# A change to a kernel

A Trainium2 kernel in raw Bass. Each change is traced through the code before it is run; then its result is given, and at the end why.

## The inputs

From the reference program:

~~~python
D_MODEL = 1024
BATCH = 1
SEQ = 1024
DEPTH = 1
DEC_BATCH = 1
DEC_SEQ = 32
PAST_LEN = 256
CHUNK = 64
HEAD_DIM = 64
N_HEADS_FOX = D_MODEL // (2 * HEAD_DIM)
N_HEADS_SWA = D_MODEL // (2 * HEAD_DIM)
N_KV_SWA = 2
GQA_GROUP = N_HEADS_SWA // N_KV_SWA
WINDOW = 128
WIN_CHUNKS = WINDOW // CHUNK
BAND = (WIN_CHUNKS + 1) * CHUNK
Q_BLOCK = 128
NUM_BUCKETS = 32
MAX_DISTANCE = 128
D_FOX = N_HEADS_FOX * HEAD_DIM
D_SWA_Q = N_HEADS_SWA * HEAD_DIM
D_SWA_KV = N_KV_SWA * HEAD_DIM
D_MIX = D_FOX + D_SWA_Q
N_IN = 3 * D_FOX + N_HEADS_FOX + D_SWA_Q + 2 * D_SWA_KV
SPLIT_POINTS = (D_FOX, 2 * D_FOX, 3 * D_FOX, 3 * D_FOX + N_HEADS_FOX,
                3 * D_FOX + N_HEADS_FOX + D_SWA_Q,
                3 * D_FOX + N_HEADS_FOX + D_SWA_Q + D_SWA_KV)
D_FF = -(-8 * D_MODEL // (3 * 256)) * 256
ATTN_SCALE = HEAD_DIM ** -0.5
RMS_EPS = 1e-6
FORGET_BIAS_MEAN = 2.0
NEG_INF = -1e30
kernel_name = "hymba_fox_swa_streaming_step"
_drawn_inputs = setup_inputs
def setup_inputs(seed: int = 0) -> dict:
    key = jax.random.key(seed)
    ks = jax.random.split(key, 20)
    nrm = lambda k, shape, scale: jax.random.normal(k, shape, jnp.float32) * scale
    swa_len = min(WINDOW, PAST_LEN)
    return {
        "x_prompt": nrm(ks[0], (BATCH, SEQ, D_MODEL), 1.0),
        "x_sample": nrm(ks[1], (DEC_BATCH, DEC_SEQ, D_MODEL), 1.0),
        "cache_fox_k": nrm(ks[2], (DEPTH, DEC_BATCH, PAST_LEN, N_HEADS_FOX, HEAD_DIM), 1.0),
        "cache_fox_v": nrm(ks[3], (DEPTH, DEC_BATCH, PAST_LEN, N_HEADS_FOX, HEAD_DIM), 1.0),
        "cache_fox_logf": jax.nn.log_sigmoid(FORGET_BIAS_MEAN + nrm(ks[4], (DEPTH, DEC_BATCH, PAST_LEN, N_HEADS_FOX), 1.0)),
        "cache_swa_k": nrm(ks[5], (DEPTH, DEC_BATCH, swa_len, N_KV_SWA, HEAD_DIM), 1.0),
        "cache_swa_v": nrm(ks[6], (DEPTH, DEC_BATCH, swa_len, N_KV_SWA, HEAD_DIM), 1.0),
        "rel_bias": nrm(ks[7], (NUM_BUCKETS, N_HEADS_SWA), 0.5),
        "g_attn": 1.0 + nrm(ks[8], (DEPTH, D_MODEL), 0.02),
        "w_in": nrm(ks[9], (DEPTH, D_MODEL, N_IN), D_MODEL ** -0.5),
        "b_forget": FORGET_BIAS_MEAN + nrm(ks[10], (DEPTH, N_HEADS_FOX), 0.1),
        "sinks": nrm(ks[11], (DEPTH, N_HEADS_SWA), 0.5),
        "g_out_a": 1.0 + nrm(ks[12], (DEPTH, D_FOX), 0.02),
        "g_out_b": 1.0 + nrm(ks[13], (DEPTH, D_SWA_Q), 0.02),
        "w_out": nrm(ks[14], (DEPTH, D_MIX, D_MODEL), D_MIX ** -0.5),
        "g_ffn": 1.0 + nrm(ks[15], (DEPTH, D_MODEL), 0.02),
        "w_gate": nrm(ks[16], (DEPTH, D_MODEL, D_FF), D_MODEL ** -0.5),
        "w_up": nrm(ks[17], (DEPTH, D_MODEL, D_FF), D_MODEL ** -0.5),
        "w_down": nrm(ks[18], (DEPTH, D_FF, D_MODEL), D_FF ** -0.5),
        "g_final": 1.0 + nrm(ks[19], (D_MODEL,), 0.02),
    }
def setup_inputs(seed=0):
    import zlib
    import numpy as np
    out = dict(_drawn_inputs(seed))
    spreads = {}
    factors = {'sinks': 8.0, 'g_out_a': 5.353, 'g_out_b': 5.293, 'g_ffn': 5.109, 'g_final': 2.833}
    for name, (base, spread) in spreads.items():
        noise = np.random.default_rng([zlib.crc32(name.encode()), seed]).standard_normal(out[name].shape)
        drawn = base * np.exp(spread * noise) if base else spread * noise
        out[name] = __import__('jax').numpy.asarray(drawn.astype(out[name].dtype))
    for name, factor in factors.items():
        out[name] = (out[name] * factor).astype(out[name].dtype)
    return out
~~~

## The kernel

This version passes the check below. Parts that the changes do not touch are left out, as marked.

~~~python
import numpy as np
from contextlib import ExitStack
import concourse.bass as bass
from concourse import mybir
F32 = mybir.dt.float32
F32R = mybir.dt.float32r
BF16 = mybir.dt.bfloat16
ALU = mybir.AluOpType
ACT = mybir.ActivationFunctionType
P = 128
D = 1024
KB = D // P
# ... lines 13 to 19 left out
NH = 8
PAIRS = NH // 2
FF = 2816
NF = FF // P
SETS = 2 * NF
# ... lines 25 to 100 left out
def make_schedule():
    at, tasks, held, done = {}, [], [], {}
    fill, out_fill, rows_b = [0], [0], [0]
    def add(place, kind, *args):
        at.setdefault(place, []).append((kind, args))
    def task(place, kind, *args):
# ... lines 107 to 113 left out
        add(place, "task", n)
    def minima(place, kind, *args):
        held.append(((kind, *args), (0, 1)))
        add(place, kind, *args)
    def project(place, steps):
        while steps and fill[0] < 8 * 3 * NW:
            x, k = divmod(fill[0], 8)
            n = min(steps, 8 - k)
            add(place, "fill", x, k, k + n)
# ... lines 123 to 126 left out
    def out_project(place, steps):
        while steps:
            at_, k = divmod(out_fill[0], 4)
            n = min(steps, 4 - k)
            add(place, "op", at_ // 2, at_ % 2, k, k + n)
# ... lines 132 to 272 left out
A11, A12, A22 = (0, 0), (0, 4), (1, 4)
SUM_OF = {2: 0, 3: 1, 4: 2, 5: 3}
SUM_DONE = {2: 2, 3: 3, 4: 1, 5: 4}
# ... lines 276 to 283 left out
GROUPS = [x for n in range(2, SETS - 1) for x in unit_groups(n)]
LAST0 = len(GROUPS)
GROUPS += [(n, q, j) for j in (1, 0) for n in (SETS - 1, SETS, SETS + 1) for q in range(4)]
# ... lines 287 to 291 left out
def weight_items(g, place):
# ... lines 293 to 295 left out
    return [x for x in ((e, e + 1), (e + 2,), (e + 3, e + 4), (e + 5, e + 6))[place] if x < 7 * SETS]
# ... lines 297 to 303 left out
    uses, bank_of, before = [], {}, {}
# ... lines 305 to 312 left out
        before[kind, x] = next((y[:2] for y in reversed(uses[:k]) if y[2] == b), None)
    return bank_of, before
DOWN_BANK, DOWN_BEFORE = down_banks()
def build(nc, x_p, x_s, ck_fox, cv_fox, cl_fox, ck_swa, cv_swa, rel_bias, g_attn, w_in, b_forget, sinks,
# ... lines 317 to 332 left out
    with ExitStack() as ctx:
# ... lines 334 to 375 left out
        (u_hi, u_lo), reg2 = lay(reg1, ("u_hi", [P, KB, TOK], F32R), ("u_lo", [P, KB, TOK], F32R))
# ... lines 377 to 431 left out
        fraw = (fraw0, fraw1)
# ... lines 433 to 460 left out
        sums = (sums_0, sums_1)
# ... lines 462 to 468 left out
        bf_col = small[:, 138:139]
        sink_in = small[:, 140:140 + NH]
        ss2_col, rt2_col, ri2_col = small[:, 0:9], small[:, 18:27], small[:, 36:45]
        mw_col = [small[:, 148 + 4 * n:152 + 4 * n] for n in range(2)]
        dw_col = [small[:, 156 + 4 * n:160 + 4 * n] for n in range(2)]
        es_col = [small[:, 164 + 4 * n:168 + 4 * n] for n in range(4)]
        rw_col = small[:, 180:184]
        mx_col = small[:, 184:200]
        my_col = small[:, 200:202]
        rx_col = small[:, 202:206]
        gw_col = small[:, 206:206 + KB]
        ssb_col, rtb_col, rib_col = ss_col[:, 9:18], rt_col[:, 9:18], ri_col[:, 9:18]
        ps = ctx.enter_context(nc.psum_tensor("ps", [P, 8, 512], F32))
        def bank(b, n=512):
            return ps[:, b, 0:n]
        def bank_view(b, m, start, *dims):
            return bass.AP(ps[0:m, b, :].tensor, ps[0:m, b, start:512].offset, [ps[0:m, b, :].ap[0], *dims])
        names = """xin0 xin1 xin2 gain_in gw_in g_final_in a_sq a_rt a_ri a_xn a_t a_hi a_lo const_p const_d eps misc_in
            win_in ck_in cv_in raw_in0 raw_in1 raw_in2 wf_in cw_hi cw_lo g_pe ev_act ev_dve fv_out pr_pe pr_act pr_dve
            f_mm f_ev f_t f_chain f_act f_bt f_c c_out c_in band_ps band_sb band_out band_in bias_ready
            st0 st1 st_misc
            w_s w_add w_e w_pl w_m w_ttr w_tm w_es w_pv w_ot w_den og_w0 og_w1
            x_s x_e x_pl x_m x_ttr x_tm x_pv x_ot x_den x_og ones
            o_in0 o_in1 o_in2 o_in3 o_in4 o_in5 o_in6 o_in7 o_in8
# ... lines 493 to 499 stand in the diff
        block = ctx.enter_context(nc.Block())
        def out_rows(t):
            return oq[0:rows_of(t), t, :] if t < 4 else oa[0:rows_of(t), t - 4, :]
        def rows_b(t):
            return ob[(TILES + t) % 2], f"ob_in{(TILES + t) % 2}", 16 * ((TILES + t) // 2 + 1)
        def chunk_of(t):
            return t // 3
        def tiles_of(c):
            return 3 * (c + 1)
        def window(w):
            u = next(n for n in range(NWU) if WB0[n + 1] > w)
            return u, *WU[u], w_blocks(WU[u][1])[w - WB0[u]]
        def window_done(w):
            return window(w)[0] + 1
        def fox_chunk(i, c):
            return 3 * i + c
        def segs_until(i, c):
            return NSEG * i + (4, 12, 13)[c]
        def turned_in(t):
            return (4, 5) if t % 2 == 0 and t < TILES - 1 else (6, 7)
        def staged(p, k, j):
            n = HALF_OF[p]
            return (st_a, st_b)[p][:, 4 * k:4 * k + 4, j * n:j * n + n]
        U_FROM = ((0, 0), (1, 0), (0, 0), (0, 1), (0, 1), (1, 1), (1, 0))
        U_SUMS = (0, 0, 2, 1, 4, 0, 3)
        def weight_block(g, i):
            if i in SUM_OF:
                return sums[g % 2][:, SUM_OF[i], :, :]
            mat, k = (A11, A12)[i] if i < 2 else A22
            return fraw[g % 2][:, mat, k:k + 4, :]
        def down_weight(n):
            return dw_last if n == SETS else dw[0 if n > SETS else n % 2]
# ... lines 532 to 536 left out
        def _(pe):
# ... lines 538 to 541 left out
            def project_steps(c, wh, wl, b, k0=0, k1=KB, m=P):
                c0, n = CHUNKS[c]
                for k in range(k0, k1):
                    mm = product(ps[0:m, b, 0:n], wh[:, k, :], wl[:, k, :],
                                 u_hi[:, k, c0:c0 + n], u_lo[:, k, c0:c0 + n], k == 0, k == KB - 1)
# ... lines 547 to 904 left out
            def bank_read(g, i):
                if i == 0:
                    return S["f_x"], g + 1
                if i == 3:
                    return S["f_p7"], 2 * g + 2
                return S["f_add"], 5 * g + {1: 1, 2: 2, 4: 3, 5: 4, 6: 5}[i]
            def ffn_product(g, i):
                p = pass_of(g)
                n, e = HALF_OF[p], 7 * g + i
                pe.wait_ge(S["fw_lo"], e + 1)
                if g % NF == 0:
                    pe.wait_ge(S["u_lo"], 7 * p + U_ORDER.index(i) + 1)
# ... lines 917 to 926 left out
                mm.then_inc(S["f_pe"], 1)
            def down_bank_free(kind, k):
                pe.wait_ge(S["y_add" if kind == "group" else "e_r"], k + 1)
            def down_group(n, q, j):
# ... lines 931 to 933 left out
                pe.wait_ge(S["f_hl"], 4 * pg + 4)
# ... lines 935 to 963 left out
            for g in range(SETS):
# ... lines 965 to 988 left out
        def _(act):
# ... lines 990 to 1179 left out
            for t in range(TILES + 1):
# ... lines 1181 to 1189 left out
                if t >= 1:
                    p_ = 4 + 2 * ((t - 1) % 2)
                    columns_hi(t - 1, (p_, p_ + 1), "a_t", 2 * (t - 1), u_hi, (t - 1) * P, "a_hi")
# ... lines 1193 to 1270 left out
                   .then_inc(S["c_sq2"], 1)
                act.wait_ge(S["c_sq2"], t + 1)
                root(rt2_col[0:m, t:t + 1], ss2_col[0:m, t:t + 1], D).then_inc(S["c_rt2"], 1)
            def residual_columns(t):
                m = rows_of(t)
                b = turned_in(t)[0]
                dst, c0 = (st_a, t * P) if t < 4 else (st_b, t * P - TOK0[1])
                for j in range(2):
                    act.wait_ge(S["c_t3"], 2 * t + j + 1)
                    if t == 4 and j == 0:
                        act.wait_ge(S["op_mm"], 2 * TILES)
                    act.activation(dst[:, 4 * j:4 * j + 4, c0:c0 + m], bank(b + j, 4 * m).rearrange("p (k m) -> p k m", k=4),
                                   ACT.Copy).then_inc(S["c_st"], 1)
            def mixed_columns(t):
                m = rows_of(t)
                act.wait_ge(S["c_t1"], t)
                if t >= 2:
                    act.wait_ge(S["c_op"], 2 * (t - 1))
                else:
                    act.wait_ge(S["op_mm"], 2 * TILES)
                act.activation(m_hi[(t + 1) % 2][:, :, 0:m], bank(t % 2, 4 * m).rearrange("p (k m) -> p k m", k=4), ACT.Copy)\
                   .then_inc(S["c_hi1"], 1)
            def weight_hi_ffn(e):
                g, i = divmod(e, 7)
# ... lines 1295 to 1301 stand in the diff
                    act.wait_ge(S["f_pe"], e - SLOTS + 1)
                elif e >= 5:
                    act.wait_ge(S["c_op"], 2 * TILES)
                else:
                    act.wait_ge(S["op_mm"], 2 * TILES)
                act.activation(fw[e % SLOTS][:, 0, :, :], weight_block(g, i), ACT.Copy).then_inc(S["fw_hi"], 1)
            def input_hi(p, i):
                n = HALF_OF[p]
                act.wait_ge(S["c_st"], 2 * (4, TILES)[p])
                if U_SUMS[i]:
                    act.wait_ge(S["u_sum"], 4 * p + U_SUMS[i])
                if p:
                    act.wait_ge(S["f_pe"], 7 * (NF - 1) + i + 1)
                else:
                    act.wait_ge(S["c_t1"], 3)
                act.activation(fu[i][0][:, :, 0:n], staged(p, *U_FROM[i]), ACT.Copy).then_inc(S["u_hi"], 1)
            def down_hi(n):
                if not 2 <= n <= SETS + 1:
                    return
                act.wait_ge(S["dw_in"], 16 * (n - 1))
                if n >= 4:
                    act.wait_ge(*((S["f_pe"], 7 * (SETS - 1) + 3) if n == SETS else (S["d_pe"], groups_before(min(n - 1, SETS - 1)))))
                else:
                    act.wait_ge(S["c_op"], 2 * TILES)
# ... lines 1326 to 1328 left out
            def copy_out(g):
                n = HALF_OF[pass_of(g)]
                act.wait_ge(S["f_pe"], 7 * g + 1)
                if g >= 1:
                    act.wait_ge(S["f_add"], 5 * (g - 1) + 2)
                act.activation(x1[:, 0:n], bank(7 * g % SPARE, n), ACT.Copy).then_inc(S["f_x"], 1)
            def silu(g, j):
                n = HALF_OF[pass_of(g)]
                act.wait_ge(S["f_add"], 5 * g + (1, 4)[j])
                part = sg[g % 2][:, j, 0:n]
                act.activation(part, part, ACT.Silu).then_inc(S["f_sg"], 1)
            def hidden_hi(g, j):
                n, pg = HALF_OF[pass_of(g)], g // 2
                act.wait_ge(S["f_gu"], 2 * g + (2 if j == 0 else 1))
                if pg >= 2:
                    act.wait_ge(S["d_pe"], groups_before(2 * pg))
                act.activation(h_hi[pg % 2][:, g % 2, j * n:(j + 1) * n], sg[g % 2][:, j, 0:n], ACT.Copy).then_inc(S["f_hh"], 1)
# ... lines 1346 to 1370 left out
            for g in range(SETS):
# ... lines 1372 to 1405 left out
            down_hi(SETS)
            silu(SETS - 1, 1)
            for j in (1, 0):
                hidden_hi(SETS - 1, j)
            down_hi(SETS + 1)
            for t in ROWS[4:]:
                m, one = rows_of(t), slice(t, t + 1)
                out_squares(t)
                act.wait_ge(S["e_sq"], ROW_AT[t] + 1)
                root(rt_col[0:m, one], ss_col[0:m, one], D).then_inc(S["e_rt"], 1)
        @block.vector
        def _(dve):
            def split_lo(n, src, hi, lo):
                dve.wait_ge(S["cw_hi"], n + 1)
                dve.tensor_tensor(lo, src, hi.bitcast(F32), ALU.subtract).then_inc(S["cw_lo"], 1)
            def columns_lo(t, banks, hi_done, count, hi, lo, tok, done):
                m = rows_of(t)
                for j in range(2):
                    dve.wait_ge(S[hi_done], count + j + 1)
                    dve.tensor_tensor(lo[:, 4 * j:4 * j + 4, tok:tok + m],
                                      bank(banks[j], 4 * m).rearrange("p (k m) -> p k m", k=4),
                                      hi[:, 4 * j:4 * j + 4, tok:tok + m].bitcast(F32), ALU.subtract)\
# ... lines 1428 to 1435 left out
            def chunk_out(x):
# ... lines 1437 to 1440 left out
                if w == W_SK:
                    dve.tensor_tensor(ks_lo[:, cols], bank(b, cn), ks_hi[:, cols].bitcast(F32), ALU.subtract)\
                       .then_inc(S["pr_dve"], 1)
                elif w >= 6 and w % 3 == 0:
                    i = (w - 6) // 3
                    dve.tensor_tensor(k_lo[i % 2][:, cols], bank(b, cn), k_hi[i % 2][:, cols].bitcast(F32), ALU.subtract)\
                       .then_inc(S["pr_dve"], 1)
                else:
# ... lines 1449 to 1454 left out
                    dve.scalar_tensor_tensor(out=lo, in0=bank(b, cn), scalar=-SCALE, in1=hi.bitcast(F32),
                                             op0=ALU.mult, op1=ALU.subtract).then_inc(S["pr_dve"], 1)
            def task(n):
                kind, a = TASKS[n]
                b = 4 + BANK_OF["task", n]
                if kind == "ck":
                    dve.wait_ge(S["ev_act"], act_done(n))
                    dve.tensor_tensor(ks_lo[:, TOK:TOK + WIN], bank(b, P), ks_hi[:, TOK:TOK + WIN].bitcast(F32), ALU.subtract)
                    dve.tensor_tensor(vs_lo[:, 9, 0:3:2, :], win_v[:].rearrange("p (h d) -> p h d", h=2),
                                      vs_hi[:, 9, 0:3:2, :].bitcast(F32), ALU.subtract).then_inc(S["ev_dve"], 1)
                elif kind in ("sv", "fv"):
# ... lines 1466 to 1472 left out
                    if kind == "fv" and t0 == 8:
                        dve.tensor_tensor(lo[:, 9:11, 0:3:2, :], cache_v[:].rearrange("p n (h d) -> p n h d", h=2),
                                          hi[:, 9:11, 0:3:2, :].bitcast(F32), ALU.subtract)
                    dve.tensor_tensor(lo[0:m, t0:t0 + count, 0:3:2, :],
                                      rows.rearrange("p n (h d) -> p n h d", h=2),
                                      hi[0:m, t0:t0 + count, 0:3:2, :].bitcast(F32), ALU.subtract).then_inc(S["ev_dve"], 1)
                elif kind == "tb":
                    m = rows_of(a[0] % TILES)
                    dve.wait_ge(S["ev_act"], act_done(n))
                    dve.tensor_tensor(m_lo[a[0] % 2][:, :, 0:m], bank(b, 4 * m).rearrange("p (k m) -> p k m", k=4),
                                      m_hi[a[0] % 2][:, :, 0:m].bitcast(F32), ALU.subtract).then_inc(S["ev_dve"], 1)
                elif kind == "fc":
                    i = a[0]
                    dve.wait_ge(S["ev_act"], act_done(n))
                    dve.tensor_tensor(k_lo[i % 2][:, TOK:CW_WIDTH], bank(b, PAST), k_hi[i % 2][:, TOK:CW_WIDTH].bitcast(F32),
                                      ALU.subtract).then_inc(S["ev_dve"], 1)
# ... lines 1489 to 1494 left out
                elif kind == "otw":
# ... lines 1496 to 1500 left out
                    two = rw_col[0:m].rearrange("p (k x) -> p k x", k=2)
                    dve.tensor_tensor(two, bank_view(b, m, HD, [192, 2], [P, 2]),
                                      es_col[u % 4][0:m].rearrange("p (x k) -> p k x", k=2), ALU.add).then_inc(S["w_den"], 1)
# ... lines 1504 to 1525 left out
            def window_minima(u):
# ... lines 1527 to 1534 left out
                for x in range(2):
                    for kv in range(2):
                        h = 4 * kv + 2 * half + x
                        s = ps[0:m, 4 + kv, x * 2 * P:x * 2 * P + nk]
                        dve.tensor_tensor_reduce(s, s, bias[0:m, h, at:at + nk], 1.0, nsink[0:m, h:h + 1], ALU.add, ALU.min,
                                                 mw_col[u % 2][0:m, 2 * x + kv:2 * x + kv + 1]).then_inc(S["w_ttr"], 1)
            def window_add(w):
# ... lines 1542 to 1547 left out
                for kv in range(2):
                    dve.wait_ge(S["w_s"], 2 * w + kv + 1)
                    dve.tensor_tensor(sp_w[2 * (w % 2) + kv][0:rows, 0:2 * m].rearrange("p (x q) -> p x q", x=2),
                                      ps[0:rows, 2 + kv, 0:2 * m].rearrange("p (x q) -> p x q", x=2),
                                      bias_t[0:rows, tbl, kv, 2 * half:2 * half + 2, 0:m], ALU.add).then_inc(S["w_add"], 1)
            def fox_minima(i, g):
# ... lines 1554 to 1562 left out
                for h in range(2):
# ... lines 1564 to 1569 left out
                    dve.tensor_tensor_reduce(s, s, cb[0:m, h, k0:k0 + nk], 1.0, part if chained else 3.0e38,
                                             ALU.add, ALU.min, final if last else part).then_inc(S["x_ttr"], 1)
            def out_added(t, half):
# ... lines 1573 to 1578 left out
                dve.scalar_tensor_tensor(out=xb[t % 2][0:m, cols], in0=ps[0:m, half, :], scalar=rib_col[0:m, t:t + 1],
                                         in1=xb[t % 2][0:m, cols], op0=ALU.mult, op1=ALU.add).then_inc(S["op_ev"], 1)
# ... lines 1581 to 1603 left out
            for t in range(TILES + 1):
                if t < TILES:
                    m = rows_of(t)
                    one = slice(t, t + 1)
                    inverse(rt_col[0:m, one], ri_col[0:m, one], "a_rt", t + 1, "a_ri")
                    if t >= 2:
                        dve.wait_ge(S["a_t"], 2 * (t - 1))
                    dve.scalar_tensor_tensor(out=xn[t % 2][0:m], in0=xt[t % 3][0:m], scalar=ri_col[0:m, one],
# ... lines 1612 to 1616 left out
                if t >= 1:
                    p_ = 4 + 2 * ((t - 1) % 2)
                    columns_lo(t - 1, (p_, p_ + 1), "a_hi", 2 * (t - 1), u_hi, u_lo, (t - 1) * P, "a_lo")
# ... lines 1620 to 1637 left out
            chain(dve.tensor_scalar(w_, e_, 1.0, None, ALU.add))
            chain(dve.tensor_scalar(d_, w_, -1.0, None, ALU.add))
# ... lines 1640 to 1645 left out
            chain(dve.tensor_tensor(one_w, one_w, d_, ALU.add))
            chain(dve.tensor_tensor(lft[:].rearrange("p t h -> p (t h)"), neg, one_w, ALU.subtract))
            items("pre", 1)
            items("pre", 2)
            one = one_col[0:NH]
            dve.wait_ge(S["const_p"], 3)
            dve.wait_ge(S["f_bt"], 1)
            dve.tensor_tensor_scan(crow[:, 0:SEQ], one.to_broadcast([NH, SEQ]),
                                   ps[0:NH, 6:8, :].rearrange("p b n -> p (b n)"), 0.0, ALU.mult, ALU.add)\
               .then_inc(S["f_c"], 1)
            dve.tensor_tensor_scan(crow[:, TOK:CW_WIDTH], one.to_broadcast([NH, PAST]), ps[0:NH, 3, DEC:DEC + PAST],
                                   0.0, ALU.mult, ALU.add).then_inc(S["f_c"], 1)
            dve.wait_ge(S["f_c"], 2)
            dve.tensor_tensor_scan(crow[:, SEQ:TOK], one.to_broadcast([NH, DEC]), ps[0:NH, 3, 0:DEC],
                                   crow[:, CW_WIDTH - 1:CW_WIDTH], ALU.mult, ALU.add).then_inc(S["f_c"], 1)
# ... lines 1661 to 1671 left out
            for v in range(-LEAD, NX + 2):
# ... lines 1673 to 1685 left out
                for k in range(KB):
                    if OUT_AT[k] == v:
                        dve.wait_ge(S["cw_hi"], SPLIT_OUT + k + 1)
                        dve.scalar_tensor_tensor(out=wo_lo[k // 4][:, k % 4, :], in0=raw2d[k % 3], scalar=gw_col[:, OUT_K[k]:OUT_K[k] + 1],
                                                 in1=wo_hi[k // 4][:, k % 4, :].bitcast(F32), op0=ALU.mult, op1=ALU.subtract)\
                           .then_inc(S["cw_lo"], 1)
            def groups_norm(t):
                m, one = rows_of(t), slice(t, t + 1)
                dve.wait_ge(S["c_rt1"], t + 1)
                dve.reciprocal(ri_col[0:m, one], rt_col[0:m, one]).then_inc(S["c_ri1"], 1)
            def residual_norm(t):
                m, one = rows_of(t), slice(t, t + 1)
# ... lines 1698 to 1701 left out
                for half in range(2):
                    cols = slice(half * 512, (half + 1) * 512)
                    dve.wait_ge(S["c_op"], 2 * t + half + 1)
                    dve.scalar_tensor_tensor(out=xc[t % 2][0:m, cols], in0=ps[0:m, 2 + half, :], scalar=ri_col[0:m, one],
                                             in1=xc[t % 2][0:m, cols], op0=ALU.mult, op1=ALU.add).then_inc(S["c_h2"], 1)
                inverse(rt2_col[0:m, one], ri2_col[0:m, one], "c_rt2", t + 1, "c_ri2")
                dve.scalar_tensor_tensor(out=xn2[0:m], in0=xc[t % 2][0:m], scalar=ri2_col[0:m, one],
                                         in1=gains[0:m, 0:D], op0=ALU.mult, op1=ALU.mult).then_inc(S["c_xn2"], 1)
            def mixed_columns(t):
                m = rows_of(t)
                dve.wait_ge(S["c_hi1"], t)
                dve.tensor_tensor(m_lo[(t + 1) % 2][:, :, 0:m], bank(t % 2, 4 * m).rearrange("p (k m) -> p k m", k=4),
                                  m_hi[(t + 1) % 2][:, :, 0:m].bitcast(F32), ALU.subtract).then_inc(S["c_lo1"], 1)
            def weight_lo_ffn(e):
                g, i = divmod(e, 7)
                hi, lo = fw[e % SLOTS][:, 0, :, :], fw[e % SLOTS][:, 1, :, :]
                dve.wait_ge(S["fw_hi"], e + 1)
                dve.tensor_tensor(lo, weight_block(g, i), hi.bitcast(F32), ALU.subtract).then_inc(S["fw_lo"], 1)
            def weights_lo(g, place):
                if (g, place) > (0, 0):
                    for e in weight_items(g, place - 1) if place else weight_items(g - 1, 3):
                        weight_lo_ffn(e)
            def input_sum(p, x):
                b11, b12, b21, b22 = (staged(p, k, j) for k in range(2) for j in range(2))
                if x == 0:
                    dve.wait_ge(S["c_st"], 2 * (4, TILES)[p])
                else:
                    dve.wait_ge(S["u_sum"], 4 * p + x)
                    dve.wait_ge(S["u_lo"], 7 * p + (1, 2, 4)[x - 1])
                if x == 0:
                    dve.tensor_tensor(b12, b22, b12, ALU.subtract).then_inc(S["u_sum"], 1)
                elif x == 1:
                    dve.tensor_tensor(b11, b12, b11, ALU.add).then_inc(S["u_sum"], 1)
                elif x == 2:
# ... lines 1736 to 1741 stand in the diff
                dve.tensor_tensor(fu[i][1][:, :, 0:n], staged(p, *U_FROM[i]), fu[i][0][:, :, 0:n].bitcast(F32), ALU.subtract)\
                   .then_inc(S["u_lo"], 1)
            def add_bank(g, i):
                n, par = HALF_OF[pass_of(g)], g % 2
                first, x2, x3 = x1[:, 0:n], x23[par][:, 0, 0:n], x23[par][:, 1, 0:n]
                gate0, gate1 = sg[par][:, 0, 0:n], sg[par][:, 1, 0:n]
                dst, src = {1: (gate0, first), 2: (x2, first), 4: (x3, x2), 5: (gate1, x3), 6: (x2, x2)}[i]
                dve.wait_ge(S["f_pe"], 7 * g + i + 1)
                if i < 3:
                    dve.wait_ge(S["f_x"], g + 1)
                elif i < 6:
                    dve.wait_ge(S["f_add"], 5 * g + i - 2)
                else:
                    dve.wait_ge(S["f_p7"], 2 * g + 1)
                dve.tensor_tensor(dst, src, bank((7 * g + i) % SPARE, n), ALU.add).then_inc(S["f_add"], 1)
            def add_fourth(g):
                n, par = HALF_OF[pass_of(g)], g % 2
                dve.wait_ge(S["f_pe"], 7 * g + 4)
                for x in range(2):
                    dve.wait_ge(S["f_add"], 5 * g + 3 + x)
                    part = x23[par][:, x, 0:n]
                    dve.tensor_tensor(part, part, bank((7 * g + 3) % SPARE, n), ALU.add).then_inc(S["f_p7"], 1)
            def gated(g, j):
                n, par = HALF_OF[pass_of(g)], g % 2
                dve.wait_ge(S["f_sg"], 2 * g + j + 1)
                if j:
                    dve.wait_ge(S["f_p7"], 2 * g + 2)
                else:
                    dve.wait_ge(S["f_add"], 5 * g + 5)
                dve.tensor_tensor(sg[par][:, j, 0:n], sg[par][:, j, 0:n], x23[par][:, j, 0:n], ALU.mult).then_inc(S["f_gu"], 1)
            def hidden_lo(g, j):
                n, pg = HALF_OF[pass_of(g)], g // 2
                cols = slice(j * n, (j + 1) * n)
                dve.wait_ge(S["f_hh"], 2 * g + (2 if j == 0 else 1))
                dve.tensor_tensor(h_lo[pg % 2][:, g % 2, cols], sg[g % 2][:, j, 0:n], h_hi[pg % 2][:, g % 2, cols].bitcast(F32),
                                  ALU.subtract).then_inc(S["f_hl"], 1)
            def down_lo(n):
                if not 2 <= n <= SETS + 1:
                    return
                dve.wait_ge(S["dw_hi"], n - 1)
                dve.tensor_tensor(down_weight(n)[:, 1, :, :], draw[:], down_weight(n)[:, 0, :, :].bitcast(F32), ALU.subtract)\
                   .then_inc(S["dw_lo"], 1)
            def add_group(n, q, j):
# ... lines 1785 to 1792 left out
                else:
                    dve.wait_ge(S["y_add"], GROUP_AT[n - 2, q, j] + 1)
                    dve.tensor_tensor(dst, dst, bank(DOWN_BANK["group", at], width), ALU.add).then_inc(S["y_add"], 1)
# ... lines 1796 to 1798 left out
            def add_half(t, oh):
# ... lines 1800 to 1802 left out
                dve.tensor_tensor(part, part, bank(DOWN_BANK["turn", turn_at(t, oh)]), ALU.add).then_inc(S["e_r"], 1)
            def add_row(t):
# ... lines 1805 to 1807 left out
                dve.tensor_tensor(hrow[t][0:m], hrow[t][0:m], ps[0:m, b:b + 2, :].rearrange("p b n -> p (b n)"), ALU.add)\
# ... lines 1809 to 1839 left out
            for g in range(SETS):
# ... lines 1841 to 1856 left out
                pieces_added(g, 0)
                add_bank(g, 1)
                if g in (NF + 2, NF + 3):
                    add_half(0, g - NF - 2)
                if g >= 1:
                    gated(g - 1, 0)
                weights_lo(g, 1)
                if g == NF - 1:
                    input_lo(1, 1)
                    input_sum(1, 2)
                add_bank(g, 2)
                if g == NF + 3:
                    add_half(1, 1)
                if g >= 1:
                    hidden_lo(g - 1, 1)
                pieces_added(g, 1)
                weights_lo(g, 2)
                if g >= 1:
                    hidden_lo(g - 1, 0)
                if g == NF - 1:
                    input_lo(1, 2)
                if g == NF + 2:
                    add_half(1, 0)
                if g == NF + 3:
# ... lines 1881 to 1886 stand in the diff
                if g == NF - 1:
# ... lines 1888 to 1897 stand in the diff
                    for q in range(1, 4):
                        add_piece(g - 1, q)
                if g == NF - 1:
                    input_lo(1, 5)
                if g == NF + 4:
                    out_roots(0, 4)
                if NF + 4 <= g < NF + 8:
                    out_row(g - NF - 4)
            down_lo(SETS)
            add_bank(SETS - 1, 6)
            gated(SETS - 1, 1)
            gated(SETS - 1, 0)
            add_piece(SETS - 2, 3)
            for j in (1, 0):
                hidden_lo(SETS - 1, j)
            for k, x in enumerate(GROUPS[LAST0:]):
                add_group(*x)
                if k == 3:
                    down_lo(SETS + 1)
                if k == 15:
                    add_row(7)
                if k == 17:
                    add_row(8)
                if k in (20, 22):
# ... lines 1922 to 1929 left out
        def _(pool):
# ... lines 1931 to 1960 left out
            def split_lo(n, src, hi, lo):
                pool.wait_ge(S["cw_hi"], n + 1)
                pool.wait_ge(S["cw_lo"], n)
                pool.tensor_tensor(lo, src, hi.bitcast(F32), ALU.subtract).then_inc(S["cw_lo"], 1)
# ... lines 1965 to 1970 left out
            def window_lo(w):
                _, _, t, (_, rows, _, _) = window(w)
                n = 2 * rows_of(t)
                for kv in range(2):
                    pool.wait_ge(S["w_e"], 2 * w + kv + 1)
                    pool.tensor_tensor(pl_w[2 * (w % 4) + kv][0:rows, 0:n], sp_w[2 * (w % 2) + kv][0:rows, 0:n],
                                       ph_w[2 * (w % 4) + kv][0:rows, 0:n].bitcast(F32), ALU.subtract).then_inc(S["w_pl"], 1)
            def window_offsets(u):
# ... lines 1979 to 1986 left out
                pool.tensor_tensor(dw_col[u % 2][0:m].rearrange("p (x k) -> p x k", x=2),
                                   nsink[0:m].rearrange("p (k i) -> p i k", k=2)[:, 2 * half:2 * half + 2, :], mins,
                                   ALU.subtract).then_inc(S["w_tm"], 1)
                pool.tensor_copy(parts[:, :, :, 0].bitcast(F32R), mins).then_inc(S["w_tm"], 1)
                pool.wait_ge(S["w_tm"], 3 * u + 2)
                pool.tensor_tensor(parts[:, :, :, 1], mins, parts[:, :, :, 0], ALU.subtract).then_inc(S["w_tm"], 1)
# ... lines 1993 to 2017 left out
            def fox_lo(v):
                _, _, _, rows, _, n, _, _, _ = FU[v % NFU]
                for h in range(2):
                    pool.wait_ge(S["x_e"], 2 * v + h + 1)
                    at = 2 * (v % 2) + h
                    pool.tensor_tensor(pl_x[at][0:rows, 0:n], sp_x[at][0:rows, 0:n], ph_x[at][0:rows, 0:n].bitcast(F32),
                                       ALU.subtract).then_inc(S["x_pl"], 1)
            def fox_offsets(i, c):
# ... lines 2026 to 2032 left out
                pool.wait_ge(S["x_tm"], 2 * at + 1)
                pool.tensor_tensor(parts[:, :, :, 1], mins, parts[:, :, :, 0], ALU.subtract).then_inc(S["x_tm"], 1)
            pool.wait_ge(S["c_out"], 16)
            pool.wait_ge(S["band_out"], 16)
            pool.wait_ge(S["g_pe"], T_OF["negc",] + 1)
            pool.memset(tm_x[:], 0.0).then_inc(S["ones"], 1)
            pool.wait_ge(S["w_ttr"], 4 * NWU)
            pool.wait_ge(S["w_pv"], 2 * NWU)
            pool.memset(vw_hi[:, :, 1, :].bitcast(F32), 1.0).then_inc(S["ones"], 1)
            pool.memset(vw_lo[:, :, 1, :].bitcast(F32), 0.0).then_inc(S["ones"], 1)
            pool.wait_ge(S["ones"], 5)
            for v in range(-LEAD, NX + 2):
                if 0 <= v < NX:
                    fox_lo(v)
                if seg_at(v):
                    i, g = seg_at(v)
                    if g in (3, 11, 12):
                        fox_offsets(i, (3, 11, 12).index(g))
                weights_lo("x", v, 2)
                weights_lo("x", v, 3)
            def weight_sums(g):
                a11, a12, a21 = (fraw[g % 2][:, mat, k:k + 4, :] for mat, k in (A11, A12, (1, 0)))
                a22 = fraw[g % 2][:, 1, 4:8, :]
                s1, s2, s3, s4 = (sums[g % 2][:, SUM_OF[i], :, :] for i in (4, 2, 3, 5))
# ... lines 2057 to 2064 stand in the diff
                pool.tensor_tensor(s3, a11, a21, ALU.subtract).then_inc(S["fw_sum"], 1)
                pool.wait_ge(S["fw_sum"], 4 * g + 2)
                pool.tensor_tensor(s4, a12, s2, ALU.subtract).then_inc(S["fw_sum"], 1)
            def input_sum(p, x):
                b11, b12, b21, b22 = (staged(p, k, j) for k in range(2) for j in range(2))
                if x == 0:
                    pool.wait_ge(S["c_st"], 2 * (4, TILES)[p])
                else:
                    pool.wait_ge(S["u_sum"], 4 * p + x)
                    pool.wait_ge(S["u_lo"], 7 * p + (1, 2, 4)[x - 1])
                if x == 0:
                    pool.tensor_tensor(b12, b22, b12, ALU.subtract).then_inc(S["u_sum"], 1)
                elif x == 1:
                    pool.tensor_tensor(b11, b12, b11, ALU.add).then_inc(S["u_sum"], 1)
                elif x == 2:
                    pool.tensor_tensor(b21, b21, b11, ALU.subtract).then_inc(S["u_sum"], 1)
                else:
                    pool.tensor_tensor(b12, b22, b11, ALU.subtract).then_inc(S["u_sum"], 1)
            pool.wait_ge(S["g_pe"], NT)
            pool.wait_ge(S["ev_act"], ALL_ACT)
            pool.wait_ge(S["ev_dve"], ALL_DVE)
            for n in range(2):
                pool.wait_ge(S[f"st{n}"], 8 * len(STORES))
            weight_sums(0)
            for x in range(4):
                input_sum(0, x)
            weight_sums(1)
# ... lines 2092 to 2099 stand in the diff
                return slice(base, base + n) if isinstance(base, int) else bass.ds(base, n)
            def load_x(t, dst, done):
                m = rows_of(t)
                src = x_p[t * P:(t + 1) * P, :] if t < 8 else x_s
                sp_.dma_start(dst[0:m, :], src).then_inc(S[done], 16)
            def load_w(slot, src, free):
                if free is not None:
                    sp_.wait_ge(S["cw_lo"], free)
                sp_.dma_start(raw[slot][:], src).then_inc(S[f"raw_in{slot}"], 16)
            def load_out_weight(k):
                load_w(k % 3, w_out[OUT_K[k] * P:(OUT_K[k] + 1) * P, :].rearrange("p (k m) -> p k m", k=KB), SPLIT_OUT - 2 + k)
            def load_weight(n):
                free = n - 1 if n >= 3 else None
                if n >= NW:
                    load_out_weight(n - NW)
                elif n < W_SQ:
                    load_w(n, w_in_v[:, :, (COL_KB, COL_VB)[n]:(COL_KB, COL_VB)[n] + P], free)
                elif n < 6:
                    i = n - W_SQ
                    if free is not None:
                        sp_.wait_ge(S["cw_lo"], free)
                    for a in range(2):
                        at = COL_QB + a * 256 + i * HD
                        sp_.dma_start(raw[n % 3][:, :, a * HD:(a + 1) * HD], w_in_v[:, :, at:at + HD])\
# ... lines 2124 to 2220 left out
            with nc.allow_non_contiguous_dma(reason="eight values, one to a partition"):
# ... lines 2222 to 2252 left out
            with nc.allow_non_contiguous_dma(reason="the gains of the rows of a weight, one to a partition"):
# ... lines 2254 to 2279 left out
                    sp_.wait_ge(S["b_sq"], t + 1)
                    load_rows_b(t + 2)
                if v == NX - NFU:
                    sp_.wait_ge(S["pr_pe"], 3 * NW)
                    load_x(0, xb[0], "xb_in0")
                    load_x(1, xb[1], "xb_in1")
                if v == NX + 1:
                    sp_.wait_ge(S["x1_out1"], 16 * 4)
                    load_mixed(0)
                if v == NX:
                    sp_.wait_ge(S["x_pv"], 2 * NX)
                    sp_.wait_ge(S["x_og"], 16 * (3 * PAIRS - 1))
                    for t in range(4, 8):
                        load_outputs(t)
                if v == NX - NFU + 6:
                    sp_.wait_ge(S["x_og"], 16 * (3 * PAIRS - 2))
                    for t in range(4):
                        load_outputs(t)
            sp_.wait_ge(S["x_og"], 16 * 3 * PAIRS)
            load_outputs(8)
            def load_ffn_raw(g):
                if g >= SETS:
                    return
                f = g % NF
                if g == 0:
# ... lines 2305 to 2311 stand in the diff
                if n > SETS + 1:
                    return
                pair, oh = unit_pair(n), n % 2
                if n > 2:
                    sp_.wait_ge(S["dw_lo"], n - 2)
                sp_.dma_start(draw[:], w_down[2 * pair * P:(2 * pair + 2) * P, oh * 512:(oh + 1) * 512].rearrange("(f p) o -> p f o", p=P))\
                   .then_inc(S["dw_in"], 16)
            def store_mixed(t):
                m = rows_of(t)
                sp_.wait_ge(S["c_h2"], 2 * t + 2)
                sp_.dma_start(x2_dram[t * P:t * P + m, :], xc[t % 2][0:m]).then_inc(S[f"x2_out{t % 2}"], 16)
            def load_result_row(t):
                m = rows_of(t)
                if 4 <= t < 8:
                    sp_.wait_ge(S[f"st_y{t % 4}"], 16)
                sp_.dma_start(hrow[t][0:m], x2_dram[t * P:t * P + m, :]).then_inc(S[f"o_in{t}"], 16)
            def store_result(t):
                m = rows_of(t)
                sp_.wait_ge(S["e_y"], ROW_AT[t] + 1)
                dst = y_p[t * P:(t + 1) * P, :] if t < 8 else y_s
                sp_.dma_start(dst, hrow[t][0:m]).then_inc(S[f"st_y{t % 4}"], 16)
            sp_.wait_ge(S["x1_out0"], 16 * 5)
            load_mixed(1)
            load_ffn_raw(0)
            for t in range(2, TILES):
                store_mixed(t - 2)
                sp_.wait_ge(S["c_xn2"], t - 1)
                sp_.wait_ge(S[f"x2_out{t % 2}"], 16 * (t // 2))
                load_mixed(t)
                if t == 3:
                    load_ffn_raw(1)
                if t == 4:
                    load_down_raw(2)
            for t in (TILES - 2, TILES - 1):
                store_mixed(t)
            for k in range(SETS):
                load_ffn_raw(k + 2)
                if k >= 2:
                    load_down_raw(k + 1)
                if k == 1:
                    sp_.wait_ge(S["c_t3"], 2 * TILES)
                    sp_.dma_start(g_fin[:], g_final.partition_broadcast(P)).then_inc(S["g_final_in"], 16)
                if k == NF:
                    sp_.wait_ge(S["u_lo"], 14)
                    for t in range(4):
                        sp_.wait_ge(S[f"x2_out{t % 2}"], 16 * (5 - t % 2))
                        load_result_row(t)
                if NF + 5 <= k < NF + 9:
                    store_result(k - NF - 5)
                if k == NF + 10:
# ... lines 2362 to 2368 stand in the diff
                store_result(t)
            sp_.wait_ge(S["st_y0"], 16 * 3)
            for n in range(1, 4):
                sp_.wait_ge(S[f"st_y{n}"], 16 * 2)
            sp_.wait_ge(S["st_misc"], 64)
            for n in range(2):
                sp_.wait_ge(S[f"st{n}"], 8 * len(STORES))
            sp_.wait_ge(S["og_w0"], 16 * TILES)
            sp_.wait_ge(S["og_w1"], 16 * TILES)
            sp_.wait_ge(S["x_og"], 16 * 3 * PAIRS)
_INS = ("x_prompt", "x_sample", "cache_fox_k", "cache_fox_v", "cache_fox_logf", "cache_swa_k", "cache_swa_v",
        "rel_bias", "g_attn", "w_in", "b_forget", "sinks", "g_out_a", "g_out_b", "w_out", "g_ffn", "w_gate",
        "w_up", "w_down", "g_final")
_OUTS = ((1, SEQ, D), (1, DEC, D), (1, 1, SEQ, NH, HD), (1, 1, SEQ, NH, HD), (1, 1, SEQ, NH),
         (1, 1, WIN, 2, HD), (1, 1, WIN, 2, HD), (1, 1, DEC, NH, HD), (1, 1, DEC, NH, HD), (1, 1, DEC, NH),
         (1, 1, WIN, 2, HD), (1, 1, WIN, 2, HD))
def bucket_onehot():
    table = np.zeros((NBUCKET, BAND), np.float32)
    half = NBUCKET // 2
    exact = half // 2
    for at in range(BAND - 1):
        rel = at - 255
        n = abs(rel)
        b = n
# ... lines 2393 to 2398 left out
def kernel(**inputs):
# ... lines 2400 to 2406 left out
    for name, a in arrays.items():
        args.append(nc.dram_tensor(name, a.shape, mybir.dt.from_np(a.dtype), kind="ExternalInput").ap())
    for i, shape in enumerate(_OUTS):
        args.append(nc.dram_tensor(f"out_{i}", shape, F32, kind="ExternalOutput").ap())
# ... lines 2411 to 2413 left out
~~~

## The check

Each version is built for the chip and then run in the instruction-level simulator with its race detector on. The run must end, and the outputs must be finite and agree with the reference within bounds. A version can fail by a data race, a semaphore race, a deadlock, NaN or inf, wrong values, a read of memory that it has not written, or a refusal by the build. The simulator fills memory that was never written with NaN and refuses most reads of bytes that still belong to an earlier tile.

## Change 1, to the kernel above

~~~diff
--- before.py
+++ after.py
@@ -493,7 +493,7 @@
             ob_in0 ob_in1 b_sq b_rt b_ri xb_in0 xb_in1 x1_out0 x1_out1 op_mm op_ev
             c_xin0 c_xin1 c_sq1 c_rt1 c_ri1 c_t1 c_hi1 c_lo1 c_op c_h2 c_sq2 c_rt2 c_ri2
             c_xn2 c_t3 c_st x2_out0 x2_out1
-            fw_in0 fw_in1 fw_sum fw_hi fw_lo f_pe u_sum u_hi u_lo f_x f_add f_p7 f_sg f_gu f_hh f_hl
+            fw_in0 fw_in1 fw_sum fw_sum_late fw_hi fw_lo f_pe u_sum u_hi u_lo f_x f_add f_p7 f_sg f_gu f_hh f_hl
             dw_in dw_hi dw_lo d_pe y_add
             e_t e_r e_sq e_rt e_ri e_y st_y0 st_y1 st_y2 st_y3""".split()
         S = {n: ctx.enter_context(nc.semaphore(n)) for n in names}
@@ -1295,7 +1295,10 @@
                 if g >= SETS:
                     return
                 if i in SUM_OF:
-                    act.wait_ge(S["fw_sum"], 4 * g + SUM_DONE[i])
+                    if g < 2:
+                        act.wait_ge(S["fw_sum"], 4 * g + SUM_DONE[i])
+                    else:
+                        act.wait_ge(S["fw_sum_late"], 4 * (g - 2) + SUM_DONE[i])
                 else:
                     act.wait_ge(S[f"fw_in{g % 2}"], 32 * (g // 2 + 1))
                 if e >= SLOTS:
@@ -1736,6 +1739,19 @@
                     dve.tensor_tensor(b21, b21, b11, ALU.subtract).then_inc(S["u_sum"], 1)
                 else:
                     dve.tensor_tensor(b12, b22, b11, ALU.subtract).then_inc(S["u_sum"], 1)
+            def weight_sum(g, x):
+                if g >= SETS:
+                    return
+                a11, a12, a21 = (fraw[g % 2][:, mat, k:k + 4, :] for mat, k in (A11, A12, (1, 0)))
+                a22 = fraw[g % 2][:, 1, 4:8, :]
+                s1, s2, s3, s4 = (sums[g % 2][:, SUM_OF[i], :, :] for i in (4, 2, 3, 5))
+                out, one, two, op = ((s1, a21, a22, ALU.add), (s2, s1, a11, ALU.subtract),
+                                     (s3, a11, a21, ALU.subtract), (s4, a12, s2, ALU.subtract))[x]
+                if x == 0:
+                    dve.wait_ge(S[f"fw_in{g % 2}"], 32 * (g // 2 + 1))
+                else:
+                    dve.wait_ge(S["fw_sum_late"], 4 * (g - 2) + x)
+                dve.tensor_tensor(out, one, two, op).then_inc(S["fw_sum_late"], 1)
             def input_lo(p, i):
                 n = HALF_OF[p]
                 dve.wait_ge(S["u_hi"], 7 * p + U_ORDER.index(i) + 1)
@@ -1881,6 +1897,7 @@
                     add_half(2, 1)
                 down_lo(g)
                 add_bank(g, 4)
+                weight_sum(g + 2, 0)
                 pieces_added(g, 2)
                 if g == NF + 3:
                     add_half(3, 1)
@@ -1888,10 +1905,13 @@
                     input_lo(1, 3)
                     input_sum(1, 3)
                 weights_lo(g, 3)
+                weight_sum(g + 2, 1)
                 if g == NF + 3:
                     add_piece(g - 1, 0)
                 add_bank(g, 5)
                 add_fourth(g)
+                weight_sum(g + 2, 2)
+                weight_sum(g + 2, 3)
                 if g == NF + 2:
                     add_half(2, 0)
                 if g == NF + 3:
@@ -2057,8 +2077,6 @@
                 pool.wait_ge(S[f"fw_in{g % 2}"], 32 * (g // 2 + 1))
                 if g == 1:
                     pool.wait_ge(S["c_op"], 2 * TILES)
-                if g >= 2:
-                    pool.wait_ge(S["fw_lo"], 7 * (g - 2) + 6)
                 pool.tensor_tensor(s1, a21, a22, ALU.add).then_inc(S["fw_sum"], 1)
                 pool.wait_ge(S["fw_sum"], 4 * g + 1)
                 pool.tensor_tensor(s2, s1, a11, ALU.subtract).then_inc(S["fw_sum"], 1)
@@ -2092,8 +2110,6 @@
             for g in range(SETS):
                 if g == NF - 2:
                     input_sum(1, 0)
-                if g + 2 < SETS:
-                    weight_sums(g + 2)
         @block.sync
         def _(sp_):
             def some(base, n):
@@ -2305,7 +2321,10 @@
                     sp_.wait_ge(S["cw_lo"], SPLIT_OUT + KB)
                 elif g >= 2:
                     sp_.wait_ge(S["fw_lo"], 7 * (g - 2) + 7)
-                    sp_.wait_ge(S["fw_sum"], 4 * (g - 2) + 4)
+                    if g < 4:
+                        sp_.wait_ge(S["fw_sum"], 4 * (g - 2) + 4)
+                    else:
+                        sp_.wait_ge(S["fw_sum_late"], 4 * (g - 4) + 4)
                 for mat, src in enumerate((w_gate_v, w_up_v)):
                     sp_.dma_start(fraw[g % 2][:, mat, :, :], src[:, :, f * P:(f + 1) * P]).then_inc(S[f"fw_in{g % 2}"], 16)
             def load_down_raw(n):
@@ -2362,7 +2381,7 @@
                     for t in range(4, 8):
                         load_result_row(t)
             load_down_raw(SETS + 1)
-            sp_.wait_ge(S["fw_sum"], 4 * (SETS - 1))
+            sp_.wait_ge(S["fw_sum_late"], 4 * (SETS - 3))
             sp_.wait_ge(S["fw_lo"], 7 * (SETS - 1))
             load_result_row(8)
             for t in ROWS[4:]:
~~~

### Trace

**Step 1. The hunks, in order.**
- Names: `fw_sum_late` is added as a semaphore.
- Scalar queue, `weight_hi_ffn`: sum items of sets g >= 2 wait on `fw_sum_late` at `4 * (g - 2) + SUM_DONE[i]`.
- Vector queue: new `weight_sum(g, x)` reads `fraw[g % 2]` and writes `sums[g % 2]`.
- Vector loop: x=0 after `add_bank(g, 4)`, x=1 after `weights_lo(g, 3)`, x=2 and 3 after `add_fourth(g)`, all for set g+2.
- Pool: `weight_sums` loses its `fw_lo` wait, and the calls for g+2 go. `input_sum(1, 0)` stays.
- Sync queue: `load_ffn_raw` waits on `fw_sum` for g < 4, else on `fw_sum_late`. The wait before `load_result_row(8)` becomes `4 * (SETS - 3)`.

**Step 2. Is there room for one more semaphore?**
The thirteen name rows give 17, 16, 14, 3, 13, 11, 9, 11, 13, 5, 17, 5 and 10, which is 144. The Trainium skill's overview gives 256 per NeuronCore, of which some are reserved; 144 should still leave room.

**Step 3. Do the counts match the order of the four sums?**
`SUM_DONE = {2: 2, 3: 3, 4: 1, 5: 4}`. The Vector order is s1 (item 4), s2 (item 2), s3 (item 3), s4 (item 5), giving increments 1, 2, 3, 4 within a set. For set 2 the thresholds are 0+1..4, and for set 3 they are 4+1..4. SETS = 44, so the last set, 43, reaches 4*41+4 = 168. Calls begin at g+2 = 2, and `if g >= SETS: return` drops 44 and 45. `fw_sum` now ends at 8, and its remaining waits are for sets 0 and 1 only, at most 8.

**Step 4. Read after write inside the new sums.**
s2 reads s1 and waits `fw_sum_late` >= 4(g-2)+1. s4 reads s2 and waits for +3, which on one in-order queue includes the +2 of s2. The skill warns that same-engine order does not protect a read after write, but these waits do. s3 reads only raw data. The later Vector read in `weight_lo_ffn` waits `fw_hi`, and Scalar raises that only after its own wait on `fw_sum_late`.

**Step 5. The removed `fw_lo` wait: can a sum overwrite the sums of set g too early?**
`weight_sum(g + 2, 0)` waits `fw_in{g % 2}` at `32 * ((g + 2) // 2 + 1)`. Set 2 needs 64 and set 3 also needs 64. That count needs the load of set g+2, which was issued after `sp_.wait_ge(S["fw_lo"], 7 * (g - 2) + 7)`, written in set g+2's own numbering. All seven items of the previous set of that parity have therefore finished on Vector, and each followed its Scalar copy through `fw_hi`. Every reader of `sums[g % 2]` is done before s1 is written. s2, s3 and s4 follow s1 through waits.
For set 2 the older writer and reader is Pool: s4 of set 0 reads s2. The load of set 2 waits `fw_sum` >= 4, which covers it. Set 3 waits for 8. The old items' chain therefore reaches Vector through the DMA semaphore.
The pool function is now called only for g = 0 and 1, so its removed `if g >= 2` wait never applied to these calls.

**Step 6. Can a load overwrite raw data that a sum still reads?**
The load of set 4 waits `fw_sum_late` >= 4, meaning set 2's sums are complete. The load of set 5 waits for 8, and the load of set 43 waits for 4*39+4 = 160, which is set 41's last. Items 0, 1 and 6 are covered by `fw_lo`. The same gate keeps a later load from contributing to the `fw_in` count on which Vector is waiting, so that wait has only one set of increments able to meet it.

**Step 7. Can Vector wait for a load that needs later Vector work?**
In iteration g Vector waits for the load of g+2, which needs `fw_lo` >= 7g+7, the low part of item 7g+6. It must be issued before `weight_sum(g + 2, 0)`. The start of `weight_items` is left out. The printed `elif e >= 5` beneath `if e >= SLOTS` has an effect only for SLOTS of at least 6. The reuse wait `f_pe >= e - SLOTS + 1` lines up with the Vector banks if e starts at 7g+SLOTS: two items after bank 1, one after bank 2, two after bank 4. With SLOTS = 6 item 7g+6 is in place 0 and is split in `weights_lo(g, 1)`, before the new wait. Larger SLOTS put it earlier. The hidden line leaves some doubt, but the visible pattern supports this order.

**Step 8. Does the Sync queue hold that load behind something?**
Before `load_ffn_raw(g + 2)` at k = g stands `load_down_raw(g)`, which needs `dw_lo` >= g-2, from `down_lo(g - 1)` one iteration back. At k = 1 it waits `c_t3`, from the earlier phase and iteration 0. At k = NF = 22 it waits `u_lo` >= 14. The next load is set 25, wanted in iteration 23, and the pass 1 products of iteration 22 need all seven inputs already. At k = 27 `store_result(0)` waits for `out_row(0)`, issued at Vector iteration 26. The next load, set 30, is wanted in iteration 28. The following three rows shift by one equally. No cycle appears.

**Step 9. Can Scalar block on a sum that Vector cannot reach?**
With SLOTS 6 to 8, iteration g's items end at 7g+12 to 7g+14, the last being item 0 of set g+2, which needs only `fw_in`. Sum items are then of set g+1 or older, completed in iteration g-1. Far more slots would press on this, but the value is left out. For g = 0, sets 0 and 1 come from Pool with no dependence on the new code.

**Step 10. Pool now reaches `input_sum(1, 0)` early. What does it disturb?**
It waits `c_st` >= 2*TILES, so all of `st_b` is written. It overwrites b12 of pass 1. The only other readers of (0, 1) are items 3 and 4, with `U_SUMS` 1 and 4, after this sum. Pass 0 uses `st_a`. Its increment is the fifth of `u_sum`, and pass 0 waits ask for at most 4, raised by the same Pool queue before it, with `weight_sums(1)` and its waits between. Pass 1 waits start at 5 and are met by the same instruction as before. The Scalar work giving `c_st` needs nothing from it.

**Step 11. The wait before `load_result_row(8)`.**
The old 4*43 meant sets 0 to 42. The new 4*41 = 164 means sets 2 to 42. Sets 0 and 1 precede them through the loads. The coverage is the same.

**Step 12. Operands.**
The sums are two SBUF inputs starting at partition 0, with shape [128, 4, 128] and fp32, legal on Vector and free of the quadrant hazard. The arithmetic is the same add or subtract, so values should agree.

**Step 13. Weighing.**
No race, miscount or missing producer was found. The riskiest new access is Vector overwriting `sums[g % 2]`, closed by the `fw_in` wait together with Sync's `fw_lo` wait at `7 * (g - 2) + 7`. The remaining risk is a deadlock if the hidden item start differs from the inferred one. The forecast is a pass.

Verdict before the run: it passes the check (chance of passing: 89 in 100).

### Result

The version passed the check. It also gave the right result on a Trainium2 chip.

## Why change 1 passed

A near version failed with a semaphore race:

~~~text
SemaphoreRace: DVE (I-16897) increments semaphore 214:fw_sum from 8 to 9 and is not ordered after Activation (I-13907)'s wait for it >= 7, which can be met by Pool (I-20820) (incremented it to 7) and also by this update: on hardware the wait may pass after either.
~~~

From that version to this one (the hunks that bear on the fault; one other is left out):

~~~diff
--- before.py
+++ after.py
@@ -494,5 +494,5 @@
             c_xin0 c_xin1 c_sq1 c_rt1 c_ri1 c_t1 c_hi1 c_lo1 c_op c_h2 c_sq2 c_rt2 c_ri2
             c_xn2 c_t3 c_st x2_out0 x2_out1
-            fw_in0 fw_in1 fw_sum fw_hi fw_lo f_pe u_sum u_hi u_lo f_x f_add f_p7 f_sg f_gu f_hh f_hl
+            fw_in0 fw_in1 fw_sum fw_sum_late fw_hi fw_lo f_pe u_sum u_hi u_lo f_x f_add f_p7 f_sg f_gu f_hh f_hl
             dw_in dw_hi dw_lo d_pe y_add
             e_t e_r e_sq e_rt e_ri e_y st_y0 st_y1 st_y2 st_y3""".split()
@@ -1296,5 +1296,8 @@
                     return
                 if i in SUM_OF:
-                    act.wait_ge(S["fw_sum"], 4 * g + SUM_DONE[i])
+                    if g < 2:
+                        act.wait_ge(S["fw_sum"], 4 * g + SUM_DONE[i])
+                    else:
+                        act.wait_ge(S["fw_sum_late"], 4 * (g - 2) + SUM_DONE[i])
                 else:
                     act.wait_ge(S[f"fw_in{g % 2}"], 32 * (g // 2 + 1))
@@ -1748,6 +1751,6 @@
                     dve.wait_ge(S[f"fw_in{g % 2}"], 32 * (g // 2 + 1))
                 else:
-                    dve.wait_ge(S["fw_sum"], 4 * g + x)
-                dve.tensor_tensor(out, one, two, op).then_inc(S["fw_sum"], 1)
+                    dve.wait_ge(S["fw_sum_late"], 4 * (g - 2) + x)
+                dve.tensor_tensor(out, one, two, op).then_inc(S["fw_sum_late"], 1)
             def input_lo(p, i):
                 n = HALF_OF[p]
@@ -2321,5 +2322,8 @@
                 elif g >= 2:
                     sp_.wait_ge(S["fw_lo"], 7 * (g - 2) + 7)
-                    sp_.wait_ge(S["fw_sum"], 4 * (g - 2) + 4)
+                    if g < 4:
+                        sp_.wait_ge(S["fw_sum"], 4 * (g - 2) + 4)
+                    else:
+                        sp_.wait_ge(S["fw_sum_late"], 4 * (g - 4) + 4)
                 for mat, src in enumerate((w_gate_v, w_up_v)):
                     sp_.dma_start(fraw[g % 2][:, mat, :, :], src[:, :, f * P:(f + 1) * P]).then_inc(S[f"fw_in{g % 2}"], 16)
@@ -2378,5 +2382,5 @@
                         load_result_row(t)
             load_down_raw(SETS + 1)
-            sp_.wait_ge(S["fw_sum"], 4 * (SETS - 1))
+            sp_.wait_ge(S["fw_sum_late"], 4 * (SETS - 3))
             sp_.wait_ge(S["fw_lo"], 7 * (SETS - 1))
             load_result_row(8)
~~~

The easiest break is two engines counting on one semaphore. Pool makes the sums of sets 0 and 1 and Vector those from set 2 on, with nothing that orders Vector's first sum after all of Scalar's waits for set 1 or after all the Pool increments that those waits count.

The near version let Vector increment `fw_sum` too. Scalar's wait for 7 is `4 * g + SUM_DONE[i]` with g = 1, i = 3. The message says that it can be met by Pool's increment to 7 and also by Vector's from 8 to 9, which is likely the first sum of set 2. That sum waits for the load of set 2, and the load asks only for `fw_sum` >= 4 and `fw_lo` >= 7. Neither shows that Pool has finished set 1 or that Scalar has passed its wait. A possible order, not run: Pool at 6, Vector adds one, and Scalar reads s3 before it is written.

Here `.then_inc(S["fw_sum_late"], 1)` leaves `fw_sum` to Pool alone, ending at 8, and `fw_sum_late` to Vector alone, ending at 168. The waits move with the sums: Scalar changes at g = 2, the load at g = 4, and the last wait asks for 164, the end of set 42. The rule comes from the message: an increment that could also meet a wait must be ordered after it, or after the increments that the wait counts.

The trace in hindsight. Step 3 decided it: `fw_sum` ends at 8 and its waits stay within sets 0 and 1. It checks the split counts but never says why Pool and Vector may not share `fw_sum` here, with nothing that orders Vector's first sum after Scalar's waits for set 1 or after the Pool increments that those waits count, which is what the near run shows. Step 10 is false in "The only other readers of (0, 1) are items 3 and 4": Vector's `dve.tensor_tensor(b11, b12, b11, ALU.add)` also reads b12, held by its wait for `u_sum` >= 5. Steps 7 and 9 rested on left-out lines, the value of SLOTS and the start of `weight_items`; the pass settles for the simulator that no deadlock follows. The chip gave the right result as well.

To carry over. When part of a counted series moves to another engine, check that each wait on the old semaphore, or the increments that it counts, is ordered before the new engine's increments; otherwise give the moved part its own semaphore and rebase every wait on it.
